# A change to a kernel

A Trainium2 kernel in raw Bass. Each change is traced through the code before it is run; then its result is given, and at the end why.

## The inputs

From the reference program:

~~~python
D_MODEL = 1024
BATCH = 1
SEQ = 256
DEPTH = 1
HEAD_DIM = 64
DIFF_WIDTH = D_MODEL // 2
DIFF_V_DIM = 2 * HEAD_DIM
N_DIFF_HEADS = DIFF_WIDTH // DIFF_V_DIM
MOBA_WIDTH = D_MODEL - DIFF_WIDTH
N_MOBA_HEADS = MOBA_WIDTH // HEAD_DIM
MIX_WIDTH = DIFF_WIDTH + MOBA_WIDTH
DQ_COLS = N_DIFF_HEADS * 2 * HEAD_DIM
DK_COLS = N_DIFF_HEADS * 2 * HEAD_DIM
DV_COLS = N_DIFF_HEADS * DIFF_V_DIM
MQ_COLS = N_MOBA_HEADS * HEAD_DIM
MK_COLS = N_MOBA_HEADS * HEAD_DIM
MV_COLS = N_MOBA_HEADS * HEAD_DIM
IN_WIDTH = DQ_COLS + DK_COLS + DV_COLS + MQ_COLS + MK_COLS + MV_COLS
Q_BLOCK = 128
MOBA_Q_BLOCK = 64
MOBA_BLOCK = 256
MOBA_TOPK = 3
N_BUCKETS = 32
MAX_DISTANCE = 128
N_BIAS_HEADS = N_DIFF_HEADS + N_MOBA_HEADS
N_GROUPS = 4
EXPERTS_PER_GROUP = 8
N_EXPERTS = N_GROUPS * EXPERTS_PER_GROUP
EXPERT_TOPK = 2
EXPERT_FF = D_MODEL // 2
EPS = 1e-6
NEG = -1e30
kernel_name = "hymba_diff_moba_hmoe_block"
_drawn_inputs = setup_inputs
def setup_inputs(seed: int = 0) -> dict:
    key = jax.random.key(seed)
    ks = jax.random.split(key, 24)
    f32 = jnp.float32
    nrm = lambda k, shape, s: jax.random.normal(k, shape, f32) * s
    gain = lambda k, shape: 1.0 + 0.05 * jax.random.normal(k, shape, f32)
    d = D_MODEL
    return {
        "x": nrm(ks[0], (BATCH, SEQ, d), 1.0),
        "c": nrm(ks[1], (BATCH, d), 1.0),
        "w_ada": nrm(ks[2], (DEPTH, d, 6 * d), 0.5 * d ** -0.5),
        "b_ada": nrm(ks[3], (DEPTH, 6 * d), 0.01),
        "pre_mix_gain": gain(ks[4], (DEPTH, d)),
        "post_mix_gain": gain(ks[5], (DEPTH, d)),
        "pre_ffn_gain": gain(ks[6], (DEPTH, d)),
        "post_ffn_gain": gain(ks[7], (DEPTH, d)),
        "w_in": nrm(ks[8], (DEPTH, d, IN_WIDTH), d ** -0.5),
        "lambda_q1": nrm(ks[9], (DEPTH, HEAD_DIM), 0.1),
        "lambda_k1": nrm(ks[10], (DEPTH, HEAD_DIM), 0.1),
        "lambda_q2": nrm(ks[11], (DEPTH, HEAD_DIM), 0.1),
        "lambda_k2": nrm(ks[12], (DEPTH, HEAD_DIM), 0.1),
        "diff_head_gain": gain(ks[13], (DEPTH, DIFF_V_DIM)),
        "w_out": nrm(ks[14], (DEPTH, MIX_WIDTH, d), MIX_WIDTH ** -0.5),
        "rel_bias": nrm(ks[15], (N_BUCKETS, N_BIAS_HEADS), 0.5),
        "w_group": nrm(ks[16], (DEPTH, d, N_GROUPS), d ** -0.5),
        "b_group": nrm(ks[17], (DEPTH, N_GROUPS), 0.01),
        "w_expert": nrm(ks[18], (DEPTH, d, N_EXPERTS), d ** -0.5),
        "b_expert": nrm(ks[19], (DEPTH, N_EXPERTS), 0.01),
        "w_gate": nrm(ks[20], (DEPTH, N_EXPERTS, d, EXPERT_FF), d ** -0.5),
        "w_up": nrm(ks[21], (DEPTH, N_EXPERTS, d, EXPERT_FF), d ** -0.5),
        "w_down": nrm(ks[22], (DEPTH, N_EXPERTS, EXPERT_FF, d), EXPERT_FF ** -0.5),
    }
def setup_inputs(seed=0):
    import zlib
    import numpy as np
    out = dict(_drawn_inputs(seed))
    spreads = {}
    factors = {'post_ffn_gain': 4.15,
     'lambda_q1': 8.0,
     'lambda_k1': 2.767,
     'b_group': 3.262,
     'b_expert': 2.959}
    for name, (base, spread) in spreads.items():
        noise = np.random.default_rng([zlib.crc32(name.encode()), seed]).standard_normal(out[name].shape)
        drawn = base * np.exp(spread * noise) if base else spread * noise
        out[name] = jnp.asarray(drawn.astype(out[name].dtype))
    for name, factor in factors.items():
        out[name] = (out[name] * factor).astype(out[name].dtype)
    return out
~~~

## The kernel

This version passes the check below. Parts that the changes do not touch are left out, as marked.

~~~python
import math
from contextlib import ExitStack
import concourse.bass as bass
from concourse import mybir
P = 128
SEQ, D = 256, 1024
TT = SEQ // P
DC = D // P
HEAD = 64
N_DIFF, N_MOBA = 4, 8
N_BIAS = N_DIFF + N_MOBA
PAIRS = N_DIFF + N_MOBA // 2
N_BUCKETS, MAX_DISTANCE = 32, 128
N_GROUPS, PER_GROUP = 4, 8
N_EXPERTS = N_GROUPS * PER_GROUP
FF = D // 2
FC = FF // P
EPS, NEG = 1e-6, -1e30
LAMBDA_INIT = 0.8 - 0.6 * math.exp(-0.3 * 0)
UW = 2048
RING = 12
AHEAD = 2
UPE = 6
SPLITS = 6
EARLY_SPLITS = 4
SLOTS = 64
PASSES = SEQ // SLOTS
LAST_PAIR = N_EXPERTS // 2 - 1
SPARE = UPE + 3
def prologue_units():
    units = [("first", part, j) for part in (1, 0) for j in range(DC // 2)]
    ada2 = [("ada", a, k) for a in (1, 2) for k in range(DC)]
    between = (2, 3, 3, 3, 4, 1)
    for b in range(6):
        units += [("win", b, 0), ("win", b, 1)]
        units += ada2[:between[b]]
        ada2 = ada2[between[b]:]
    return units + [("wout", u, 0) for u in range(4)]
UNITS = prologue_units()
BASE = len(UNITS)
UNIT_AT = {u: n for n, u in enumerate(UNITS)}
ADA_ORDER = [u for u in UNITS if u[0] == "ada"]
def slot_of(n):
    return n % RING
def uses_of(n):
    return n // RING + 1
def buckets():
# ... lines 48 to 60 left out
def build(nc, x, c, w_ada, b_ada, pre_mix_gain, post_mix_gain, pre_ffn_gain, post_ffn_gain, w_in,
# ... lines 62 to 64 left out
    ALU, ACT, AX = mybir.AluOpType, mybir.ActivationFunctionType, mybir.AxisListType
    ctx = ExitStack()
    with ctx:
        def sb(name, shape, dt=f32, at=ctx):
            return at.enter_context(nc.sbuf_tensor(name, shape, dt))
        def sem(name):
            return ctx.enter_context(nc.semaphore(name))
        W, WL = [], []
        for slot in range(RING):
            with nc.sbuf_tensor(f"W{slot}", [P, UW], f32) as w:
                W.append(w)
            WL.append(sb(f"WL{slot}", [P, UW], f32r))
        X = sb("X", [P, TT, D])
        with nc.sbuf_tensor("Hn", [P, TT, D], f32) as h:
# ... lines 79 to 81 left out
        ident = sb("ident", [P, P])
# ... lines 83 to 87 left out
        gcols = sb("gcols", [P, DC])
        scol = sb("scol", [P, DC])
        shcol = sb("shcol", [P, DC])
        cS = sb("cS", [P, DC])
        st = sb("st", [P, 64])
        epsb = sb("epsb", [P, 1])
# ... lines 94 to 96 left out
        LE = N_EXPERTS + 1
        PG = sb("PG", [P, LE, 4, TT])
        posm = PG[:, :, 0, :].rearrange("p e t -> p t e")
        def gates(part):
            return PG[:, 0:N_EXPERTS, 1 + part, :].rearrange("p e t -> p t e")
# ... lines 102 to 112 left out
        S = sb("S", [P, 2, 2, 3 * P], at=early)
        PT = sb("PT", [P, 2, 3 * P], at=early)
# ... lines 115 to 117 left out
        before = gain[:, 0, 0:P]
        qkT = sb("qkT", [P, 16, SEQ], at=early)
        hT = sb("hT", [P, DC, SEQ], at=early)
        MOD = sb("MOD", [P, 6 * D], at=early)
        cR, gainR = PT[0:DC, 1, 0:P], PT[0:DC, 1, P:2 * P]
        scaleR, shiftR = PT[0:DC, 1, 2 * P:3 * P], PT[0:DC, 0, 2 * P:3 * P]
# ... lines 124 to 127 left out
        WH = [sb(f"WH{slot}", [P, UW], f32r) for slot in range(EARLY_SPLITS)]
        H3 = sb("H3", [P, 3, TT, D], bf16)
        GU = sb("GU", [P, 2 * FF])
        XT = sb("XT", [P, DC, 2, SLOTS], f32r)
        SG = sb("SG", [P, FC * SLOTS])
        HID = sb("HID", [P, FC, SLOTS])
        HT = sb("HT", [P, FC, 2, SLOTS], f32r)
        YH = sb("YH", [P, D], f32r)
        YL = sb("YL", [P, D], f32r)
        OH = sb("OH", [P, 2, TT, 2 * SLOTS], bf16)
        ST = sb("ST", [P, 2, SEQ], f32r)
# ... lines 139 to 141 left out
        PS = ctx.enter_context(nc.psum_tensor("PS", [P, 8, 512], f32))
        OUT = PS[:, 0:4, :].rearrange("p (t n) f -> p t (n f)", t=TT)
        ACC = PS[:, 4:8, :].rearrange("p (t n) f -> p t (n f)", t=TT)
        line_dram = nc.dram_tensor("line_dram", [N_BIAS, 3 * P], f32).ap()
        unit_in = [sem(f"unit_in{s}") for s in range(RING)]
        spare_in = sem("spare_in")
        ada_used, first_used, win_used = sem("ada_used"), sem("first_used"), sem("win_used")
        first_in = [sem(f"first_in{n}") for n in range(DC)]
        c_mm, gain_mm, gcol_ready, scale_mm, scale_ready, shift_mm, shift_ready, hT_act, hT_dve = (
            sem(n) for n in ("c_mm", "gain_mm", "gcol_ready", "scale_mm", "scale_ready", "shift_mm", "shift_ready", "hT_act", "hT_dve"))
        xT_mm = sem("xT_mm")
        c_in, x_in, ada_b_in, ada_b_rest, pre_gain_in, gain_in, tab_in, lam_in = (
            sem(n) for n in ("c_in", "x_in", "ada_b_in", "ada_b_rest", "pre_gain_in", "gain_in", "tab_in", "lam_in"))
        router_in, hgain_in, line_out, toe_in = (sem(n) for n in ("router_in", "hgain_in", "line_out", "toe_in"))
        mod_zero, rest_zero, consts, table_set, pool_step = (sem(n) for n in ("mod_zero", "rest_zero", "consts", "table_set", "pool_step"))
        c_silu, mod_mm, mod_row = (sem(n) for n in ("c_silu", "mod_mm", "mod_row"))
# ... lines 158 to 180 left out
        gained, warm = sem("gained"), sem("warm")
        block = ctx.enter_context(nc.Block())
        def projection_bank(b, half):
            return 4 + half if b == 1 else half
        def value_bank(g):
            return 6 + g % 2 if g < N_DIFF else 6
        def output_chunk(g):
            return g if g < N_DIFF else 4 + g
        CHUNKS = 4
        ON_TENSOR = (2, 3)
        def first_done(part, j):
            before_shift = DC - len(ON_TENSOR)
            if part == 1:
                return 2 * (j + 1) - (len(ON_TENSOR) if 2 * j >= ON_TENSOR[0] else 0)
            return before_shift + 2 * (j + 1) + (CHUNKS - 1 if j == DC // 2 - 1 else 0)
        def by_pairs(eng, pair):
            pair(0)
            with eng.Fori(1, LAST_PAIR) as i:
                pair(i)
            pair(LAST_PAIR)
# ... lines 201 to 211 left out
        def experts_before(i, odd, p):
            return i * 2 + (odd + N_EXPERTS * p)
        def units_before(i, odd, p, u):
            return i * (2 * UPE) + (UPE * odd + u + N_EXPERTS * UPE * p)
        def turn_in_pass(i, odd):
            return odd if isinstance(i, int) and i == 0 else 2
        def ahead(i, odd, u, p):
            return isinstance(i, int) and i == 0 and odd == 0 and u < SPLITS and p == 0
        def is_last(i, odd):
            return isinstance(i, int) and i == LAST_PAIR and odd == 1
# ... lines 222 to 239 left out
        def _(sp):
            def load(n, source):
                k = source.shape[1]
                sp.dma_start(W[slot_of(n)][:].rearrange("p (k f) -> p k f", k=k), source).then_inc(unit_in[slot_of(n)], 16)
            def wait_reader(n):
                kind, a, b = UNITS[n]
                if kind == "first" and a == 1 and 2 * b in ON_TENSOR:
                    sp.wait_ge(scale_mm, 1)
                elif kind == "first":
                    sp.wait_ge(first_used, first_done(a, b))
                elif kind == "ada":
                    sp.wait_ge(ada_used, ADA_ORDER.index(UNITS[n]) + 1)
                elif kind == "win":
                    sp.wait_ge(win_used, 2 * (a + 1))
                else:
                    sp.wait_ge(out_mm, TT)
            for n, (kind, a, b) in enumerate(UNITS):
                if n >= RING:
                    wait_reader(n - RING)
                elif n >= AHEAD:
                    sp.wait_ge(unit_in[n - AHEAD], 16)
                if kind == "first":
                    sp.dma_start(W[n][:, 0:D], w_ada[0, 2 * b * P:(2 * b + 1) * P, a * D:(a + 1) * D]).then_inc(first_in[n], 16)
                    sp.dma_start(W[n][:, D:2 * D], w_ada[0, (2 * b + 1) * P:(2 * b + 2) * P, a * D:(a + 1) * D]).then_inc(unit_in[n], 16)
                elif kind == "ada":
                    load(n, w_ada[0, b * P:(b + 1) * P, a * UW:(a + 1) * UW].rearrange("p (k f) -> p k f", k=1))
                elif kind == "win":
# ... lines 267 to 300 left out
        def _(pool):
            def on_all(row, n):
                return bass.AP(row.tensor, row.offset, [[0, P], [1, n]])
            nc.gpsimd.memset(ones[:], 1.0).then_inc(pool_step, 1)
            nc.gpsimd.memset(epsb[:], EPS).then_inc(consts, 1)
            pool.wait_ge(pool_step, 1)
            nc.gpsimd.affine_select(out=ident[:], in_=ones[:], compare_op=ALU.is_equal, fill=0.0, base=0,
# ... lines 308 to 311 left out
                           allow_small_or_imprecise_dtypes=True).then_inc(consts, 1)
            nc.gpsimd.iota(num32[:], pattern=[[0, TT], [1, N_EXPERTS]], base=-64, channel_multiplier=0,
                           allow_small_or_imprecise_dtypes=True).then_inc(consts, 1)
            nc.gpsimd.memset(MOD[:, 2 * D:], 0.0).then_inc(rest_zero, 1)
            nc.gpsimd.memset(line[:], NEG).then_inc(pool_step, 1)
            pool.wait_ge(pool_step, 2)
            pool.wait_ge(tab_in, 16)
            spread = buckets()
            for lo, hi, b in spread:
                nc.gpsimd.tensor_scalar(line[:, P - 1 + lo:P + hi], ones[0:N_BIAS, 0:1].to_broadcast([N_BIAS, hi - lo + 1]),
                                        tabT[:, b:b + 1], None, ALU.mult).then_inc(table_set, 1)
            pool.wait_ge(table_set, len(spread))
            pool.dma_start(line_dram, line[:]).then_inc(line_out, 16)
            pool.wait_ge(line_out, 16)
            pool.wait_ge(unit_in[slot_of(UNIT_AT["win", 2, 1])], 16 * uses_of(UNIT_AT["win", 2, 1]))
            pool.dma_start(toe[:], bass.AP(line_dram.tensor, 0, [[1, P], [3 * P, N_BIAS], [1, SEQ]])).then_inc(toe_in, 16)
            pool.wait_ge(unit_in[slot_of(UNIT_AT["win", 3, 1])], 16 * uses_of(UNIT_AT["win", 3, 1]))
            with nc.allow_non_contiguous_dma(reason="router columns"):
# ... lines 330 to 388 left out
        def _(act):
            def broadcast(row, n):
                return bass.AP(row.tensor, row.offset, [[0, P], [1, n]])
            with nc.allow_non_contiguous_dma(reason="small columns"):
                act.dma_start(cR, c.rearrange("b (k p) -> (b k) p", p=P)).then_inc(c_in, 16)
                act.dma_start(gainR, pre_mix_gain.rearrange("b (k p) -> (b k) p", p=P)).then_inc(pre_gain_in, 16)
                act.dma_start(scaleR, b_ada[:, D:2 * D].rearrange("b (k p) -> (b k) p", p=P)).then_inc(ada_b_in, 16)
                act.dma_start(shiftR, b_ada[:, 0:D].rearrange("b (k p) -> (b k) p", p=P)).then_inc(ada_b_in, 16)
                act.dma_start(X[:], x[0].rearrange("(t p) d -> p t d", p=P)).then_inc(x_in, 16)
                act.wait_ge(c_mm, 1)
                nc.scalar.activation(cS[:], PS[:, 0, 0:DC], ACT.Silu).then_inc(c_silu, 1)
                act.dma_start(tabT[:], rel_bias.rearrange("b h -> h b")).then_inc(tab_in, 16)
                act.wait_ge(rest_zero, 1)
                act.dma_start(MOD[0:1, 2 * D:], b_ada[:, 2 * D:]).then_inc(ada_b_rest, 16)
                act.wait_ge(gain_mm, 1)
                nc.scalar.copy(gcols[:], PS[:, 1, 0:DC]).then_inc(gcol_ready, 1)
            def root_mean(n, source, squares):
                nc.scalar.activation(squares, source, ACT.Square, accum_out=st[:, n:n + 1]).then_inc(stat_sq, 1)
                act.wait_ge(stat_sq, n + 1)
                nc.scalar.activation(st[:, n:n + 1], st[:, n:n + 1], ACT.Sqrt, bias=epsb[:], scale=1.0 / D).then_inc(stat_std, 1)
            act.wait_ge(x_in, 16)
            act.wait_ge(consts, 1)
            for t in range(TT):
                root_mean(t, X[:, t, :], Hn[:, t, :])
            for t in range(TT):
                act.wait_ge(stat_inv, t + 1)
                nc.scalar.mul(Hn[:, t, :], X[:, t, :], st[:, 48 + t:49 + t]).then_inc(h_ready, 1)
            act.wait_ge(xT_mm, 2 * TT)
            act.wait_ge(scale_ready, 1)
            for chunk in (0, 2):
                act.wait_ge(shift_mm, chunk + 1)
                nc.scalar.copy(shcol[:, 2 * chunk:2 * chunk + 2], PS[:, chunk, 0:2]).then_inc(shift_ready, 1)
                act.wait_ge(shift_ready, chunk // 2 + 1)
                for k in (2 * chunk, 2 * chunk + 1):
                    nc.scalar.activation(hT[:, k, :], PS[:, 4 + chunk, (k % 2) * SEQ:(k % 2 + 1) * SEQ], ACT.Identity,
                                         bias=shcol[:, k:k + 1], scale=scol[:, k:k + 1]).then_inc(hT_act, 1)
            def projection(half):
                b, h = half // 2, half % 2
                act.wait_ge(win_used, half + 1)
                bank = PS[:, projection_bank(b, h), :]
                if b in (2, 5):
                    nc.scalar.copy(Hn[:, h, (b // 3) * 512:(b // 3) * 512 + 512], bank).then_inc(proj_ready, 1)
                else:
                    chunk = {0: 0, 1: 4, 3: 8, 4: 12}[b] + 2 * h
                    bank = PS[:, 2 * h:2 * h + 2, 0:SEQ] if b == 0 else bank.rearrange("p (s t) -> p s t", t=SEQ)
                    nc.scalar.mul(qkT[:, chunk:chunk + 2, :], bank,
                                  HEAD ** -0.5 if b in (0, 3) else 1.0).then_inc(proj_ready, 1)
            def exps(g):
                act.wait_ge(negmax, 2 * (g + 1))
                for m in range(2):
                    for t, cols in ((0, slice(0, P)), (1, slice(P, 3 * P))):
                        col = 16 + 8 * (g % 2) + 2 * t + m
                        nc.scalar.activation(S[:, g % 2, m, cols], S[:, g % 2, m, cols], ACT.Exp,
                                             bias=st[:, col:col + 1],
                                             accum_out=st[:, col + 4:col + 5]).then_inc(exp_ready, 1)
            def transposed(g):
                act.wait_ge(pt_mm, g + 1)
# ... lines 446 to 616 left out
        def _(dve):
            steps = [0]
            def link(ins):
                steps[0] += 1
                ins.then_inc(dve_step, 1)
                dve.wait_ge(dve_step, steps[0])
            def ada(n):
                _, a, k = ADA_ORDER[n]
                at = UNIT_AT[ADA_ORDER[n]]
                dve.wait_ge(unit_in[slot_of(at)], 16 * uses_of(at))
                if n:
                    dve.wait_ge(ada_used, n)
                m = MOD[:, a * UW:(a + 1) * UW]
                nc.vector.scalar_tensor_tensor(m, W[slot_of(at)][:, :], cS[:, k:k + 1], m,
                                               ALU.mult, ALU.add).then_inc(ada_used, 1)
            first_ops = [0]
            def first(part, k, begin, end):
                at = UNIT_AT["first", part, k // 2]
                dve.wait_ge((unit_in if k % 2 else first_in)[at], 16)
                if first_ops[0]:
                    dve.wait_ge(first_used, first_ops[0])
                m = MOD[:, part * D + begin:part * D + end]
                first_ops[0] += 1
                if k == 0:
                    nc.vector.tensor_scalar(m, W[slot_of(at)][:, begin:end], cS[:, k:k + 1], None, ALU.mult).then_inc(first_used, 1)
                    return
                nc.vector.scalar_tensor_tensor(m, W[slot_of(at)][:, (k % 2) * D + begin:(k % 2) * D + end], cS[:, k:k + 1], m,
                                               ALU.mult, ALU.add).then_inc(first_used, 1)
            dve.wait_ge(c_silu, 1)
            for k in range(DC):
                if k not in ON_TENSOR:
                    first(1, k, 0, D)
            def inverse(n):
                dve.wait_ge(stat_std, n + 1)
                nc.vector.reciprocal(st[:, 48 + n:49 + n], st[:, n:n + 1]).then_inc(stat_inv, 1)
            first(0, 0, 0, D)
            inverse(0)
            inverse(1)
            for k in range(1, 4):
                first(0, k, 0, D)
            dve.wait_ge(scale_mm, 1)
            dve.wait_ge(gcol_ready, 1)
            nc.vector.scalar_tensor_tensor(scol[:], PS[:, 2, 0:DC], 1.0, gcols[:], ALU.add, ALU.mult).then_inc(scale_ready, 1)
            for k in range(4, DC - 1):
                first(0, k, 0, D)
            for chunk in range(CHUNKS):
                first(0, DC - 1, chunk * (D // CHUNKS), (chunk + 1) * (D // CHUNKS))
            dve.wait_ge(xT_mm, 2 * TT)
            for chunk in (1, 3):
                dve.wait_ge(shift_mm, chunk + 1)
                link(nc.vector.tensor_copy(shcol[:, 2 * chunk:2 * chunk + 2], PS[:, chunk, 0:2]))
                for k in (2 * chunk, 2 * chunk + 1):
                    nc.vector.tensor_scalar(hT[:, k, :], PS[:, 4 + chunk, (k % 2) * SEQ:(k % 2 + 1) * SEQ],
                                            scol[:, k:k + 1], shcol[:, k:k + 1], ALU.mult, ALU.add).then_inc(hT_dve, 1)
            dve.wait_ge(lam_in, 64)
            link(nc.vector.tensor_tensor(lams[:, 0:2, :], lams[:, 0:2, :], lams[:, 2:4, :], ALU.mult))
            nc.vector.tensor_reduce(st[:, 8:10], lams[:, 0:2, :], AX.X, ALU.add).then_inc(lam_sum, 1)
            dve.wait_ge(ada_b_rest, 16)
            for n in range(8):
                ada(n)
            dve.wait_ge(lam_exp, 1)
            link(nc.vector.tensor_tensor(st[:, 12:13], st[:, 11:12], st[:, 10:11], ALU.subtract))
# ... lines 679 to 681 left out
            dve.wait_ge(toe_in, 16)
            def scores(g):
                if g >= 2:
                    dve.wait_ge(pt_mm, g - 1)
                dve.wait_ge(score_mm, g + 1)
                s0 = 16 + 8 * (g % 2)
                for t, cols, j in ((0, slice(0, P), slice(P - 1, None, -1)), (1, slice(P, 3 * P), slice(2 * P - 1, None, -1))):
                    if g < N_DIFF:
                        bias = toe[:, g:g + 1, j].to_broadcast([P, 2, cols.stop - cols.start])
                    else:
                        h = N_DIFF + 2 * (g - N_DIFF)
                        bias = toe[:, h:h + 2, j]
                    nc.vector.tensor_tensor(S[:, g % 2, :, cols], PS[:, 2:4, cols], bias, ALU.add).then_inc(score_read, 1)
                for t, cols in ((0, slice(0, P)), (1, slice(P, 3 * P))):
                    dve.wait_ge(score_read, 2 * g + 1 + t)
                    nc.vector.tensor_reduce(st[:, s0 + 2 * t:s0 + 2 * t + 2], S[:, g % 2, :, cols], AX.X, ALU.max,
                                            negate=True).then_inc(negmax, 1)
            def probabilities(g):
                dve.wait_ge(exp_ready, 4 * (g + 1))
                s0 = 16 + 8 * (g % 2)
                inv = 32 + 4 * (g % 2)
                link(nc.vector.reciprocal(st[:, inv:inv + 4], st[:, s0 + 4:s0 + 8]))
                if g < N_DIFF:
                    for t in range(2):
                        link(nc.vector.tensor_tensor(st[:, 40 + t:41 + t], st[:, inv + 2 * t + 1:inv + 2 * t + 2], st[:, 13:14], ALU.mult))
                for t, cols in ((0, slice(0, P)), (1, slice(P, 3 * P))):
                    for m in range(2):
                        e = S[:, g % 2, m, cols]
                        r = st[:, inv + 2 * t + m:inv + 2 * t + m + 1]
                        if g < N_DIFF and m == 1:
                            r = st[:, 40 + t:41 + t]
                        ins = nc.vector.tensor_scalar(e, e, r, None, ALU.mult)
                        if g >= N_DIFF:
                            ins.then_inc(prob_ready, 1)
                        elif m == 1:
                            link(ins)
                    if g < N_DIFF:
                        nc.vector.tensor_tensor(S[:, g % 2, 0, cols], S[:, g % 2, 0, cols], S[:, g % 2, 1, cols],
                                                ALU.add).then_inc(prob_ready, 2)
            scores(0)
            probabilities(0)
            for g in range(1, PAIRS):
                scores(g)
                ada(7 + g)
                if g == PAIRS - 1:
                    ada(8 + g)
                probabilities(g)
            dve.wait_ge(rms_ready, 1)
            nc.vector.reciprocal(st[:, 56:64], st[:, 56:64]).then_inc(inv_rms, 1)
            def scale_diff(half):
                dve.wait_ge(rms_mm, half + 1)
                yd = qkT[:, 2 * half:2 * half + 2, :].rearrange("p h t -> p (h t)")
                nc.vector.scalar_tensor_tensor(yd, yd, hgain[:], PS[:, 7, :], ALU.mult, ALU.mult).then_inc(ydiff_ready, 1)
# ... lines 735 to 766 left out
            R = [rt[:, k, :, :] for k in range(10)]
            L = logits[:]
            G, E = L[:, :, 0:N_GROUPS], L[:, :, N_GROUPS:]
# ... lines 770 to 907 left out
        def _(pe):
            def arrived(unit):
                at = UNIT_AT[unit]
                pe.wait_ge(unit_in[slot_of(at)], 16 * uses_of(at))
# ... lines 912 to 921 left out
            column(PS[:, 0, 0:DC], cR, c_in).then_inc(c_mm, 1)
            column(PS[:, 1, 0:DC], gainR, pre_gain_in).then_inc(gain_mm, 1)
            def transpose_h(t, before_h, bank):
                pe.wait_ge(h_ready, before_h + t + 1)
                for half in range(2):
# ... lines 927 to 929 left out
                    last.then_inc(hT_mm, 1)
            def add_rows(out, part, k):
                return nc.tensor.matmul(out, MOD[:, part * D + k * P:part * D + (k + 1) * P], ones[:, 0:1],
                                        start=False, stop=True, skip_group_check=True)
            pe.wait_ge(ada_b_in, 32)
            nc.tensor.matmul(PS[:, 2, 0:DC], scaleR, ident[0:DC, 0:DC], start=True, stop=True)
            pe.wait_ge(c_silu, 1)
            for k in ON_TENSOR:
                at = UNIT_AT["first", 1, k // 2]
                pe.wait_ge((unit_in if k % 2 else first_in)[at], 16)
                for col in range(DC):
                    nc.tensor.matmul(PS[:, 2, col:col + 1], W[slot_of(at)][:, (k % 2) * D + col * P:(k % 2) * D + (col + 1) * P], cS[:, k:k + 1],
                                     start=False, stop=True, skip_group_check=True)
            pe.wait_ge(first_used, first_done(1, DC // 2 - 1))
            for k in range(DC):
                last = add_rows(PS[:, 2, k:k + 1], 1, k)
            last.then_inc(scale_mm, 1)
            for t in range(TT):
                pe.wait_ge(h_ready, t + 1)
                for half in range(2):
                    for k in range(4 * half, 4 * half + 4):
                        last = nc.tensor.transpose(PS[:, 4 + k // 2, (k % 2) * SEQ + t * P:(k % 2) * SEQ + (t + 1) * P],
                                                   Hn[:, t, k * P:(k + 1) * P], ident[:])
                    last.then_inc(xT_mm, 1)
            pe.wait_ge(scale_ready, 1)
            for chunk in range(CHUNKS):
                nc.tensor.matmul(PS[:, chunk, 0:2], shiftR, ident[0:DC, 2 * chunk:2 * chunk + 2], start=True, stop=True)
            for chunk in range(CHUNKS):
                pe.wait_ge(first_used, first_done(0, DC // 2 - 1) - (CHUNKS - 1 - chunk))
                for j in range(2):
                    last = add_rows(PS[:, chunk, j:j + 1], 0, 2 * chunk + j)
                last.then_inc(shift_mm, 1)
            def first_projection():
                for upper in range(2):
                    arrived(("win", 0, upper))
                    w = W[slot_of(UNIT_AT["win", 0, upper])]
                    for s in range(2 * TT):
                        if s >= 2 and not upper:
                            pe.wait_ge(hT_dve if s % 2 else hT_act, 4)
                        for k in range(4 * upper, 4 * upper + 4):
                            if s == 0 and k % 2 == 0:
                                pe.wait_ge(hT_dve if k % 4 else hT_act, 2 * (k // 4) + 2)
                            c0 = (k % 4) * 512 + s * P
                            last = nc.tensor.matmul(PS[:, s, 0:SEQ], w[:, c0:c0 + P], hT[:, k, :],
                                                    start=(k == 0), stop=(k == DC - 1))
                        if upper and s % 2:
                            last.then_inc(win_used, 1)
            def projection(b, half):
                arrived(("win", b, 0))
                arrived(("win", b, 1))
                if b >= 2:
                    pe.wait_ge(proj_ready, 2 * (b - (2 if b == 2 else 1)) + half + 1)
                w = [W[slot_of(UNIT_AT["win", b, k // 4])][:, (k % 4) * 512:(k % 4 + 1) * 512] for k in range(DC)]
                bank = projection_bank(b, half)
                if b in (2, 5):
                    for k in range(DC):
                        last = nc.tensor.matmul(PS[:, bank, :], hT[:, k, half * P:(half + 1) * P], w[k],
                                                start=(k == 0), stop=(k == DC - 1))
                else:
                    for s in range(2):
                        c0 = (2 * half + s) * P
                        for k in range(DC):
                            last = nc.tensor.matmul(PS[:, bank, s * SEQ:(s + 1) * SEQ], w[k][:, c0:c0 + P], hT[:, k, :],
                                                    start=(k == 0), stop=(k == DC - 1))
                last.then_inc(win_used, 1)
# ... lines 995 to 1005 left out
            def score(g):
                if g < N_DIFF:
                    q, k = g, 4 + g
                else:
                    q, k = 8 + g - N_DIFF, 12 + g - N_DIFF
                pe.wait_ge(proj_ready, 4 if g < N_DIFF else 10)
                if g:
                    pe.wait_ge(score_read, 2 * g)
                for t in range(TT):
                    for m in range(2):
                        half = slice(64 * m, 64 * m + 64)
                        last = nc.tensor.matmul(PS[:, 2 + m, (0 if t == 0 else P):(P if t == 0 else 3 * P)],
                                                qkT[half, q, t * P:(t + 1) * P], qkT[half, k, 0:(t + 1) * P],
                                                start=True, stop=True)
                last.then_inc(score_mm, 1)
# ... lines 1021 to 1059 left out
                    pe.wait_ge(ydiff_ready, half)
                nc.tensor.matmul(PS[:, 7, :], ones[:], diag[:, 4 * half:4 * half + 4, :].rearrange("p n q -> p (n q)"),
                                 start=True, stop=True).then_inc(rms_mm, 1)
            first_projection()
            projection(1, 0)
            projection(1, 1)
            projection(2, 0)
            projection(2, 1)
            score(0)
# ... lines 1069 to 1146 left out
            E = N_EXPERTS
# ... lines 1148 to 1262 left out
                def pair(i):
                    for odd in (0, 1):
                        n = experts_before(i, odd, p)
                        turn = turn_in_pass(i, odd)
                        gather(n, odd, turn)
                        if turn:
                            transpose_up(n - 1)
                        if turn or p:
                            prepare(n, odd)
                        if turn == 2:
                            scatter(n - 2, odd)
                        if turn:
                            pe.wait_ge(xt_ready, n + 1)
                            if turn == 1 and not p:
                                pe.wait_ge(scatT_ready, 2)
                            down(n - 1, 1 - odd)
                        gate_up(n, i, odd)
# ... lines 1280 to 1286 left out
_INS = ["x", "c", "w_ada", "b_ada", "pre_mix_gain", "post_mix_gain", "pre_ffn_gain", "post_ffn_gain", "w_in",
        "lambda_q1", "lambda_k1", "lambda_q2", "lambda_k2", "diff_head_gain", "w_out", "rel_bias",
        "w_group", "b_group", "w_expert", "b_expert", "w_gate", "w_up", "w_down"]
_OUT = ((1, 256, 1024), "float32")
def kernel(**inputs):
# ... lines 1292 to 1297 left out
    for name in _INS:
        a = _np.ascontiguousarray(inputs[name])
        arrays[f"in_{name}_dram"] = a
        args.append(nc.dram_tensor(f"in_{name}_dram", a.shape, _mybir.dt.from_np(a.dtype), kind="ExternalInput").ap())
    args.append(nc.dram_tensor("out_0_dram", _OUT[0], _mybir.dt.from_np(_np.dtype(_OUT[1])), kind="ExternalOutput").ap())
# ... lines 1303 to 1306 left out
~~~

## The check

Each version is built for the chip and then run in the instruction-level simulator with its race detector on. The run must end, and the outputs must be finite and agree with the reference within bounds. A version can fail by a data race, a semaphore race, a deadlock, NaN or inf, wrong values, a read of memory that it has not written, or a refusal by the build. The simulator fills memory that was never written with NaN and refuses most reads of bytes that still belong to an earlier tile.

## Change 1, to the kernel above

~~~diff
--- before.py
+++ after.py
@@ -20,6 +20,8 @@
 UW = 2048
 RING = 12
 AHEAD = 2
+IN_FLIGHT = 3
+HALF = 512
 UPE = 6
 SPLITS = 6
 EARLY_SPLITS = 4
@@ -28,13 +30,15 @@
 LAST_PAIR = N_EXPERTS // 2 - 1
 SPARE = UPE + 3
 def prologue_units():
-    units = [("first", part, j) for part in (1, 0) for j in range(DC // 2)]
+    halves = [[("first", part, 2 * half + j) for part in (1, 0) for j in range(2)]
+              + [("win", b, half) for b in range(2)] for half in range(2)]
+    units = halves[0] + halves[1]
     ada2 = [("ada", a, k) for a in (1, 2) for k in range(DC)]
-    between = (2, 3, 3, 3, 4, 1)
-    for b in range(6):
+    between = (4, 3, 4, 5)
+    for b in range(2, 6):
         units += [("win", b, 0), ("win", b, 1)]
-        units += ada2[:between[b]]
-        ada2 = ada2[between[b]:]
+        units += ada2[:between[b - 2]]
+        ada2 = ada2[between[b - 2]:]
     return units + [("wout", u, 0) for u in range(4)]
 UNITS = prologue_units()
 BASE = len(UNITS)
@@ -146,12 +150,14 @@
         unit_in = [sem(f"unit_in{s}") for s in range(RING)]
         spare_in = sem("spare_in")
         ada_used, first_used, win_used = sem("ada_used"), sem("first_used"), sem("win_used")
-        first_in = [sem(f"first_in{n}") for n in range(DC)]
+        first_in = {n: sem(f"first_in{n}") for n, unit in enumerate(UNITS) if unit[0] == "first"}
+        bank_zero = sem("bank_zero")
         c_mm, gain_mm, gcol_ready, scale_mm, scale_ready, shift_mm, shift_ready, hT_act, hT_dve = (
             sem(n) for n in ("c_mm", "gain_mm", "gcol_ready", "scale_mm", "scale_ready", "shift_mm", "shift_ready", "hT_act", "hT_dve"))
         xT_mm = sem("xT_mm")
-        c_in, x_in, ada_b_in, ada_b_rest, pre_gain_in, gain_in, tab_in, lam_in = (
-            sem(n) for n in ("c_in", "x_in", "ada_b_in", "ada_b_rest", "pre_gain_in", "gain_in", "tab_in", "lam_in"))
+        x_in = [sem(f"x_in{t}") for t in range(TT)]
+        c_in, ada_b_in, ada_b_rest, pre_gain_in, gain_in, tab_in, lam_in = (
+            sem(n) for n in ("c_in", "ada_b_in", "ada_b_rest", "pre_gain_in", "gain_in", "tab_in", "lam_in"))
         router_in, hgain_in, line_out, toe_in = (sem(n) for n in ("router_in", "hgain_in", "line_out", "toe_in"))
         mod_zero, rest_zero, consts, table_set, pool_step = (sem(n) for n in ("mod_zero", "rest_zero", "consts", "table_set", "pool_step"))
         c_silu, mod_mm, mod_row = (sem(n) for n in ("c_silu", "mod_mm", "mod_row"))
@@ -186,13 +192,8 @@
             return 6 + g % 2 if g < N_DIFF else 6
         def output_chunk(g):
             return g if g < N_DIFF else 4 + g
-        CHUNKS = 4
         ON_TENSOR = (2, 3)
-        def first_done(part, j):
-            before_shift = DC - len(ON_TENSOR)
-            if part == 1:
-                return 2 * (j + 1) - (len(ON_TENSOR) if 2 * j >= ON_TENSOR[0] else 0)
-            return before_shift + 2 * (j + 1) + (CHUNKS - 1 if j == DC // 2 - 1 else 0)
+        FIRST_DONE = {(1, 0): 2, (1, 1): 6, (0, 0): 10, (0, 1): 15, (1, 2): 19, (1, 3): 23, (0, 2): 27, (0, 3): 32}
         def by_pairs(eng, pair):
             pair(0)
             with eng.Fori(1, LAST_PAIR) as i:
@@ -243,10 +244,10 @@
                 sp.dma_start(W[slot_of(n)][:].rearrange("p (k f) -> p k f", k=k), source).then_inc(unit_in[slot_of(n)], 16)
             def wait_reader(n):
                 kind, a, b = UNITS[n]
-                if kind == "first" and a == 1 and 2 * b in ON_TENSOR:
-                    sp.wait_ge(scale_mm, 1)
-                elif kind == "first":
-                    sp.wait_ge(first_used, first_done(a, b))
+                if kind == "first":
+                    sp.wait_ge(first_used, FIRST_DONE[a, b])
+                    if a == 1:
+                        sp.wait_ge(scale_mm, b // 2 + 1)
                 elif kind == "ada":
                     sp.wait_ge(ada_used, ADA_ORDER.index(UNITS[n]) + 1)
                 elif kind == "win":
@@ -256,11 +257,15 @@
             for n, (kind, a, b) in enumerate(UNITS):
                 if n >= RING:
                     wait_reader(n - RING)
+                    sp.wait_ge(unit_in[slot_of(n - IN_FLIGHT)], 16 * uses_of(n - IN_FLIGHT))
                 elif n >= AHEAD:
                     sp.wait_ge(unit_in[n - AHEAD], 16)
                 if kind == "first":
-                    sp.dma_start(W[n][:, 0:D], w_ada[0, 2 * b * P:(2 * b + 1) * P, a * D:(a + 1) * D]).then_inc(first_in[n], 16)
-                    sp.dma_start(W[n][:, D:2 * D], w_ada[0, (2 * b + 1) * P:(2 * b + 2) * P, a * D:(a + 1) * D]).then_inc(unit_in[n], 16)
+                    at = a * D + b // 2 * HALF
+                    rows = w_ada[0].rearrange("(k p) n -> p k n", p=P)[:, 4 * (b % 2):4 * (b % 2) + 4, at:at + HALF]
+                    for pair, landed in ((0, first_in[n]), (1, unit_in[n])):
+                        sp.dma_start(W[n][:, 2 * pair * HALF:2 * (pair + 1) * HALF].rearrange("p (k f) -> p k f", k=2),
+                                     rows[:, 2 * pair:2 * pair + 2, :]).then_inc(landed, 16)
                 elif kind == "ada":
                     load(n, w_ada[0, b * P:(b + 1) * P, a * UW:(a + 1) * UW].rearrange("p (k f) -> p k f", k=1))
                 elif kind == "win":
@@ -312,6 +317,7 @@
                            allow_small_or_imprecise_dtypes=True).then_inc(consts, 1)
             nc.gpsimd.iota(num32[:], pattern=[[0, TT], [1, N_EXPERTS]], base=-64, channel_multiplier=0,
                            allow_small_or_imprecise_dtypes=True).then_inc(consts, 1)
+            nc.gpsimd.memset(S[:, 0, 0, 0:2 * P], 0.0).then_inc(bank_zero, 1)
             nc.gpsimd.memset(MOD[:, 2 * D:], 0.0).then_inc(rest_zero, 1)
             nc.gpsimd.memset(line[:], NEG).then_inc(pool_step, 1)
             pool.wait_ge(pool_step, 2)
@@ -391,10 +397,11 @@
                 return bass.AP(row.tensor, row.offset, [[0, P], [1, n]])
             with nc.allow_non_contiguous_dma(reason="small columns"):
                 act.dma_start(cR, c.rearrange("b (k p) -> (b k) p", p=P)).then_inc(c_in, 16)
+                for t in range(TT):
+                    act.dma_start(X[:, t, :], x[0, t * P:(t + 1) * P, :]).then_inc(x_in[t], 16)
                 act.dma_start(gainR, pre_mix_gain.rearrange("b (k p) -> (b k) p", p=P)).then_inc(pre_gain_in, 16)
                 act.dma_start(scaleR, b_ada[:, D:2 * D].rearrange("b (k p) -> (b k) p", p=P)).then_inc(ada_b_in, 16)
                 act.dma_start(shiftR, b_ada[:, 0:D].rearrange("b (k p) -> (b k) p", p=P)).then_inc(ada_b_in, 16)
-                act.dma_start(X[:], x[0].rearrange("(t p) d -> p t d", p=P)).then_inc(x_in, 16)
                 act.wait_ge(c_mm, 1)
                 nc.scalar.activation(cS[:], PS[:, 0, 0:DC], ACT.Silu).then_inc(c_silu, 1)
                 act.dma_start(tabT[:], rel_bias.rearrange("b h -> h b")).then_inc(tab_in, 16)
@@ -406,21 +413,20 @@
                 nc.scalar.activation(squares, source, ACT.Square, accum_out=st[:, n:n + 1]).then_inc(stat_sq, 1)
                 act.wait_ge(stat_sq, n + 1)
                 nc.scalar.activation(st[:, n:n + 1], st[:, n:n + 1], ACT.Sqrt, bias=epsb[:], scale=1.0 / D).then_inc(stat_std, 1)
-            act.wait_ge(x_in, 16)
             act.wait_ge(consts, 1)
+            nc.scalar.activation(st[:, 14:15], epsb[:], ACT.Sqrt).then_inc(warm, 1)
             for t in range(TT):
+                act.wait_ge(x_in[t], 16)
                 root_mean(t, X[:, t, :], Hn[:, t, :])
             for t in range(TT):
                 act.wait_ge(stat_inv, t + 1)
                 nc.scalar.mul(Hn[:, t, :], X[:, t, :], st[:, 48 + t:49 + t]).then_inc(h_ready, 1)
             act.wait_ge(xT_mm, 2 * TT)
-            act.wait_ge(scale_ready, 1)
-            for chunk in (0, 2):
-                act.wait_ge(shift_mm, chunk + 1)
-                nc.scalar.copy(shcol[:, 2 * chunk:2 * chunk + 2], PS[:, chunk, 0:2]).then_inc(shift_ready, 1)
-                act.wait_ge(shift_ready, chunk // 2 + 1)
-                for k in (2 * chunk, 2 * chunk + 1):
-                    nc.scalar.activation(hT[:, k, :], PS[:, 4 + chunk, (k % 2) * SEQ:(k % 2 + 1) * SEQ], ACT.Identity,
+            for half in range(2):
+                act.wait_ge(scale_ready, half + 1)
+                act.wait_ge(shift_ready, half + 1)
+                for k in (4 * half, 4 * half + 1):
+                    nc.scalar.activation(hT[:, k, :], PS[:, 4 + k // 2, (k % 2) * SEQ:(k % 2 + 1) * SEQ], ACT.Identity,
                                          bias=shcol[:, k:k + 1], scale=scol[:, k:k + 1]).then_inc(hT_act, 1)
             def projection(half):
                 b, h = half // 2, half % 2
@@ -430,7 +436,7 @@
                     nc.scalar.copy(Hn[:, h, (b // 3) * 512:(b // 3) * 512 + 512], bank).then_inc(proj_ready, 1)
                 else:
                     chunk = {0: 0, 1: 4, 3: 8, 4: 12}[b] + 2 * h
-                    bank = PS[:, 2 * h:2 * h + 2, 0:SEQ] if b == 0 else bank.rearrange("p (s t) -> p s t", t=SEQ)
+                    bank = bank.rearrange("p (s t) -> p s t", t=SEQ)
                     nc.scalar.mul(qkT[:, chunk:chunk + 2, :], bank,
                                   HEAD ** -0.5 if b in (0, 3) else 1.0).then_inc(proj_ready, 1)
             def exps(g):
@@ -630,49 +636,52 @@
                 nc.vector.scalar_tensor_tensor(m, W[slot_of(at)][:, :], cS[:, k:k + 1], m,
                                                ALU.mult, ALU.add).then_inc(ada_used, 1)
             first_ops = [0]
-            def first(part, k, begin, end):
-                at = UNIT_AT["first", part, k // 2]
-                dve.wait_ge((unit_in if k % 2 else first_in)[at], 16)
+            def first(part, k, half, begin=0, end=HALF):
+                at = UNIT_AT["first", part, 2 * half + k // 4]
+                dve.wait_ge((unit_in if k % 4 > 1 else first_in)[at], 16)
                 if first_ops[0]:
                     dve.wait_ge(first_used, first_ops[0])
-                m = MOD[:, part * D + begin:part * D + end]
+                m = MOD[:, part * D + half * HALF + begin:part * D + half * HALF + end]
+                w = W[slot_of(at)][:, k % 4 * HALF + begin:k % 4 * HALF + end]
                 first_ops[0] += 1
                 if k == 0:
-                    nc.vector.tensor_scalar(m, W[slot_of(at)][:, begin:end], cS[:, k:k + 1], None, ALU.mult).then_inc(first_used, 1)
+                    nc.vector.tensor_scalar(m, w, cS[:, k:k + 1], None, ALU.mult).then_inc(first_used, 1)
                     return
-                nc.vector.scalar_tensor_tensor(m, W[slot_of(at)][:, (k % 2) * D + begin:(k % 2) * D + end], cS[:, k:k + 1], m,
-                                               ALU.mult, ALU.add).then_inc(first_used, 1)
+                nc.vector.scalar_tensor_tensor(m, w, cS[:, k:k + 1], m, ALU.mult, ALU.add).then_inc(first_used, 1)
             dve.wait_ge(c_silu, 1)
-            for k in range(DC):
-                if k not in ON_TENSOR:
-                    first(1, k, 0, D)
             def inverse(n):
                 dve.wait_ge(stat_std, n + 1)
                 nc.vector.reciprocal(st[:, 48 + n:49 + n], st[:, n:n + 1]).then_inc(stat_inv, 1)
-            first(0, 0, 0, D)
-            inverse(0)
-            inverse(1)
-            for k in range(1, 4):
-                first(0, k, 0, D)
-            dve.wait_ge(scale_mm, 1)
-            dve.wait_ge(gcol_ready, 1)
-            nc.vector.scalar_tensor_tensor(scol[:], PS[:, 2, 0:DC], 1.0, gcols[:], ALU.add, ALU.mult).then_inc(scale_ready, 1)
-            for k in range(4, DC - 1):
-                first(0, k, 0, D)
-            for chunk in range(CHUNKS):
-                first(0, DC - 1, chunk * (D // CHUNKS), (chunk + 1) * (D // CHUNKS))
-            dve.wait_ge(xT_mm, 2 * TT)
-            for chunk in (1, 3):
-                dve.wait_ge(shift_mm, chunk + 1)
-                link(nc.vector.tensor_copy(shcol[:, 2 * chunk:2 * chunk + 2], PS[:, chunk, 0:2]))
-                for k in (2 * chunk, 2 * chunk + 1):
-                    nc.vector.tensor_scalar(hT[:, k, :], PS[:, 4 + chunk, (k % 2) * SEQ:(k % 2 + 1) * SEQ],
+            for half in range(2):
+                for k in range(DC):
+                    if half or k not in ON_TENSOR:
+                        first(1, k, half)
+                first(0, 0, half)
+                first(0, 1, half)
+                if half == 0:
+                    inverse(0)
+                    inverse(1)
+                first(0, 2, half)
+                dve.wait_ge(scale_mm, half + 1)
+                dve.wait_ge(gcol_ready, 1)
+                four = slice(4 * half, 4 * half + 4)
+                nc.vector.scalar_tensor_tensor(scol[:, four], PS[:, 2, 0:4], 1.0, gcols[:, four], ALU.add, ALU.mult).then_inc(scale_ready, 1)
+                for k in range(3, DC - 1):
+                    first(0, k, half)
+                first(0, DC - 1, half, 0, HALF // 2)
+                first(0, DC - 1, half, HALF // 2, HALF)
+                dve.wait_ge(shift_mm, half + 1)
+                nc.vector.tensor_copy(shcol[:, four], PS[:, 3, 0:4]).then_inc(shift_ready, 1)
+                dve.wait_ge(xT_mm, 2 * TT)
+                dve.wait_ge(shift_ready, half + 1)
+                for k in (4 * half + 2, 4 * half + 3):
+                    nc.vector.tensor_scalar(hT[:, k, :], PS[:, 4 + k // 2, (k % 2) * SEQ:(k % 2 + 1) * SEQ],
                                             scol[:, k:k + 1], shcol[:, k:k + 1], ALU.mult, ALU.add).then_inc(hT_dve, 1)
             dve.wait_ge(lam_in, 64)
             link(nc.vector.tensor_tensor(lams[:, 0:2, :], lams[:, 0:2, :], lams[:, 2:4, :], ALU.mult))
             nc.vector.tensor_reduce(st[:, 8:10], lams[:, 0:2, :], AX.X, ALU.add).then_inc(lam_sum, 1)
             dve.wait_ge(ada_b_rest, 16)
-            for n in range(8):
+            for n in range(6):
                 ada(n)
             dve.wait_ge(lam_exp, 1)
             link(nc.vector.tensor_tensor(st[:, 12:13], st[:, 11:12], st[:, 10:11], ALU.subtract))
@@ -718,14 +727,12 @@
                     if g < N_DIFF:
                         nc.vector.tensor_tensor(S[:, g % 2, 0, cols], S[:, g % 2, 0, cols], S[:, g % 2, 1, cols],
                                                 ALU.add).then_inc(prob_ready, 2)
-            scores(0)
-            probabilities(0)
-            for g in range(1, PAIRS):
+            for g in range(PAIRS):
                 scores(g)
-                ada(7 + g)
-                if g == PAIRS - 1:
-                    ada(8 + g)
+                ada(6 + g)
                 probabilities(g)
+            ada(14)
+            ada(15)
             dve.wait_ge(rms_ready, 1)
             nc.vector.reciprocal(st[:, 56:64], st[:, 56:64]).then_inc(inv_rms, 1)
             def scale_diff(half):
@@ -931,19 +938,49 @@
             def add_rows(out, part, k):
                 return nc.tensor.matmul(out, MOD[:, part * D + k * P:part * D + (k + 1) * P], ones[:, 0:1],
                                         start=False, stop=True, skip_group_check=True)
-            pe.wait_ge(ada_b_in, 32)
-            nc.tensor.matmul(PS[:, 2, 0:DC], scaleR, ident[0:DC, 0:DC], start=True, stop=True)
-            pe.wait_ge(c_silu, 1)
-            for k in ON_TENSOR:
-                at = UNIT_AT["first", 1, k // 2]
-                pe.wait_ge((unit_in if k % 2 else first_in)[at], 16)
-                for col in range(DC):
-                    nc.tensor.matmul(PS[:, 2, col:col + 1], W[slot_of(at)][:, (k % 2) * D + col * P:(k % 2) * D + (col + 1) * P], cS[:, k:k + 1],
-                                     start=False, stop=True, skip_group_check=True)
-            pe.wait_ge(first_used, first_done(1, DC // 2 - 1))
-            for k in range(DC):
-                last = add_rows(PS[:, 2, k:k + 1], 1, k)
-            last.then_inc(scale_mm, 1)
+            def scale_columns(half):
+                if half == 0:
+                    pe.wait_ge(ada_b_in, 32)
+                nc.tensor.matmul(PS[:, 2, 0:4], scaleR, ident[0:DC, 4 * half:4 * half + 4], start=True, stop=True)
+                if half == 0:
+                    pe.wait_ge(c_silu, 1)
+                    at = UNIT_AT["first", 1, 0]
+                    pe.wait_ge(unit_in[at], 16)
+                    for k in ON_TENSOR:
+                        for col in range(4):
+                            nc.tensor.matmul(PS[:, 2, col:col + 1], W[at][:, k * HALF + col * P:k * HALF + (col + 1) * P], cS[:, k:k + 1],
+                                             start=False, stop=True, skip_group_check=True)
+                pe.wait_ge(first_used, FIRST_DONE[1, 2 * half + 1])
+                for col in range(4):
+                    last = add_rows(PS[:, 2, col:col + 1], 1, 4 * half + col)
+                last.then_inc(scale_mm, 1)
+            def shift_columns(half):
+                pe.wait_ge(scale_ready, half + 1)
+                nc.tensor.matmul(PS[:, 3, 0:4], shiftR, ident[0:DC, 4 * half:4 * half + 4], start=True, stop=True)
+                for chunk in range(2):
+                    pe.wait_ge(first_used, FIRST_DONE[0, 2 * half + 1] - 1 + chunk)
+                    for col in (2 * chunk, 2 * chunk + 1):
+                        last = add_rows(PS[:, 3, col:col + 1], 0, 4 * half + col)
+                last.then_inc(shift_mm, 1)
+            def clear(bank):
+                zero = S[:, 0, 0, 0:2 * P].bitcast(bf16)
+                nc.tensor.matmul(PS[:, bank, :], zero[:, 0:P], zero, start=True, stop=True)
+            def half_projection(b, upper, slices):
+                arrived(("win", b, upper))
+                w = W[slot_of(UNIT_AT["win", b, upper])]
+                for s in slices:
+                    for k in range(4 * upper, 4 * upper + 4):
+                        if s == 0 and k % 2 == 0:
+                            pe.wait_ge(hT_dve if k % 4 else hT_act, 2 * upper + 2)
+                        c0 = (k % 4) * 512 + s * P
+                        last = nc.tensor.matmul(PS[:, projection_bank(b, s // 2), (s % 2) * SEQ:(s % 2 + 1) * SEQ], w[:, c0:c0 + P], hT[:, k, :],
+                                                start=False, stop=True, skip_group_check=True)
+                    if upper and s % 2:
+                        last.then_inc(win_used, 1)
+            scale_columns(0)
+            pe.wait_ge(bank_zero, 1)
+            clear(0)
+            clear(1)
             for t in range(TT):
                 pe.wait_ge(h_ready, t + 1)
                 for half in range(2):
@@ -951,29 +988,16 @@
                         last = nc.tensor.transpose(PS[:, 4 + k // 2, (k % 2) * SEQ + t * P:(k % 2) * SEQ + (t + 1) * P],
                                                    Hn[:, t, k * P:(k + 1) * P], ident[:])
                     last.then_inc(xT_mm, 1)
-            pe.wait_ge(scale_ready, 1)
-            for chunk in range(CHUNKS):
-                nc.tensor.matmul(PS[:, chunk, 0:2], shiftR, ident[0:DC, 2 * chunk:2 * chunk + 2], start=True, stop=True)
-            for chunk in range(CHUNKS):
-                pe.wait_ge(first_used, first_done(0, DC // 2 - 1) - (CHUNKS - 1 - chunk))
-                for j in range(2):
-                    last = add_rows(PS[:, chunk, j:j + 1], 0, 2 * chunk + j)
-                last.then_inc(shift_mm, 1)
-            def first_projection():
-                for upper in range(2):
-                    arrived(("win", 0, upper))
-                    w = W[slot_of(UNIT_AT["win", 0, upper])]
-                    for s in range(2 * TT):
-                        if s >= 2 and not upper:
-                            pe.wait_ge(hT_dve if s % 2 else hT_act, 4)
-                        for k in range(4 * upper, 4 * upper + 4):
-                            if s == 0 and k % 2 == 0:
-                                pe.wait_ge(hT_dve if k % 4 else hT_act, 2 * (k // 4) + 2)
-                            c0 = (k % 4) * 512 + s * P
-                            last = nc.tensor.matmul(PS[:, s, 0:SEQ], w[:, c0:c0 + P], hT[:, k, :],
-                                                    start=(k == 0), stop=(k == DC - 1))
-                        if upper and s % 2:
-                            last.then_inc(win_used, 1)
+            shift_columns(0)
+            half_projection(0, 0, range(4))
+            clear(4)
+            clear(5)
+            scale_columns(1)
+            half_projection(1, 0, range(3))
+            shift_columns(1)
+            half_projection(1, 0, [3])
+            half_projection(0, 1, range(4))
+            half_projection(1, 1, range(4))
             def projection(b, half):
                 arrived(("win", b, 0))
                 arrived(("win", b, 1))
@@ -1060,9 +1084,6 @@
                     pe.wait_ge(ydiff_ready, half)
                 nc.tensor.matmul(PS[:, 7, :], ones[:], diag[:, 4 * half:4 * half + 4, :].rearrange("p n q -> p (n q)"),
                                  start=True, stop=True).then_inc(rms_mm, 1)
-            first_projection()
-            projection(1, 0)
-            projection(1, 1)
             projection(2, 0)
             projection(2, 1)
             score(0)
~~~

### Trace

1. The hunks, in order.
 - Constants IN_FLIGHT=3 and HALF=512.
 - Unit order: `first` units carry 512 columns, and `win` 0 and 1 move between them.
 - Semaphores: `first_in` becomes a dict, `bank_zero` is new, `x_in` becomes a list.
 - FIRST_DONE replaces `first_done`.
 - SP: `wait_reader`, an in-flight wait, new `first` DMAs.
 - Pool: memset of S, incrementing `bank_zero`.
 - ACT: `x` loads per t, a warm Sqrt into st[:,14:15], hT by halves, an evacuation view.
 - DVE: `first` by half, scol/shcol from banks 2 and 3, six early `ada`, then one per g.
 - PE: `scale_columns`, `shift_columns`, `clear`, `half_projection` on banks 0, 1, 4, 5.

2. Unit numbering. Units 0-5 are first(1,0), (1,1), (0,0), (0,1), win(0,0), win(1,0). Units 6-11 are first(1,2), (1,3), (0,2), (0,3), win(0,1), win(1,1). Then win 2 at 12-13, ada 14-17, win 3 at 18-19, ada 20-22, win 4 at 23-24, ada 25-28, win 5 at 29-30, ada 31-35, wout 36-39. BASE stays 40. All `first` units have n < 12, so `W[n]` and `unit_in[n]` are valid, and `first_in` has keys 0-3 and 6-9.

3. Does FIRST_DONE match the DVE order? Half 0, part 1 runs k=0,1,4,5,6,7, counts 1-6, so (1,0)=2 and (1,1)=6. Part 0 runs k=0..3 as 7-10, k=4..6 as 11-13, and the split k=7 as 14 and 15: (0,0)=10, (0,1)=15. Half 1 part 1 is 16-23: 19 and 23. Part 0 is 24-27, 28-30, 31, 32: 27 and 32. All eight agree.

4. Do the DMA layouts match the reads? Unit (a,b) holds rows k=4*(b%2)..+3, columns a*D+(b//2)*512. `first` reads `k % 4 * HALF` of unit 2*half+k//4 and waits on `first_in` for k%4 of 0 or 1, else `unit_in`, as the two DMAs increment. PE reads k=2,3 of unit 0, the second DMA, after `pe.wait_ge(unit_in[at], 16)`. In half 1 no k is skipped. The values agree.

5. Can SP stall for ever? n=12 needs first_used 2 and scale_mm 1; n=16 needs win_used 2, given by half_projection(0,1), whose unit 10 was loaded already; n=17 needs 4, from unit 11. The added wait is for unit n-3, already issued by SP, with 16*uses_of (n=15: unit 12, slot 0, value 32). For the adas, the six early ones reach unit 21, whose slot 9 needs first_used 32. ada(7) at g=1 is unit 25, behind unit 24, which needs win_used 6 from projection 2. ada(11) at g=5 is unit 31, behind unit 30, which needs win_used 8; score 4 already demands `proj_ready` 10. No cycle shows in the printed lines.

6. hT by halves. ACT writes k=0,1 then 4,5; DVE writes 2,3 then 6,7. `half_projection` waits 2*upper+2 on each counter at s=0, so 2 then 4; the call with `[3]` follows one that waited. Does DVE read scol safely without its own wait? DVE waits `shift_mm` half+1, and PE increments it only after `scale_ready` half+1. That orders it.

7. Banks 2 and 3. scale_columns(1) restarts bank 2 after shift_columns(0) waited `scale_ready` 1, after DVE's read. shift_columns(1) restarts bank 3 after `scale_ready` 2; DVE waited `shift_ready` 1 before the instruction that increments it. The first part of each shift waits for count 14 or 31, covering columns 0:256 of that half. Ordered.

8. Accumulation after `clear`. The operand is 256 fp32 viewed as 512 bf16, zeroed by Pool and waited on through `bank_zero`; output is one full bank with start=True. The Trainium skill's PSUM page says such a matmul clears the written-bits of the bank and sets those of its columns, so later start=False matmuls add onto zero. The two column halves of a bank can thus interleave. Values are sound.

9. Who still reads the banks when `clear` overwrites them? Banks 4 and 5 hold the transposes of k=0..3; clear(4) and clear(5) follow half_projection(0,0), which waited hT_act 2 and hT_dve 2. Both closed. Bank 0 was read by Silu, and scale_columns(0) waits `c_silu` 1. Closed.

10. Bank 1 holds the gain columns: `column(PS[:, 1, 0:DC], gainR, pre_gain_in).then_inc(gain_mm, 1)`. ACT reads them with `nc.scalar.copy(gcols[:], PS[:, 1, 0:DC]).then_inc(gcol_ready, 1)`. Is clear(1) behind `gcol_ready`? PE's waits between the gain matmul and clear(1) are `ada_b_in` 32, `c_silu` 1, `unit_in[0]` 16, `first_used` 6 and `bank_zero` 1.
 - `c_silu` comes from the ACT instruction before the copy, so it says nothing of the copy.
 - `first_used` 6 comes from DVE, which up to there waited only for `c_silu`, the weight loads and its own counts; its `dve.wait_ge(gcol_ready, 1)` stands later, after first(0,2).
 - `bank_zero` comes from Pool before `rest_zero`, and ACT's copy itself waits for `rest_zero`.
 - The `h_ready` and `scale_ready` waits on PE, which would cover it, stand after clear(1).

11. Could unseen lines order it? Lines 912-921 precede the gain matmul, so no completed copy of that matmul's result can be waited on there. Lines 308-311 of Pool precede `bank_zero`; a wait for the copy there would hang, since the copy needs the later `rest_zero`. The old code had its first later bank 1 write after `pe.wait_ge(scale_ready, 1)`, which followed `gcol_ready`; that cover does not reach the new line. So the 512-column PE write to bank 1 and the ACT read of columns 0:8 are unordered. The PSUM page of the Trainium skill also calls such a pair on one bank and quadrant a collision.

12. Remaining places. The warm Sqrt reads epsb after `consts` 1, the epsb memset's own increment. Other uses of `warm` and st column 14 are partly left out and cannot be judged. X[:, t] is waited on per t. Pool's S memset precedes DVE's first write of S, since score(0) on PE follows the clears.

13. Weighing. Arithmetic, counts and slot reuse hold. The one fault is clear(1) against the gcols copy. In time the copy probably comes first, because first_used 6 waits for two 1 MiB loads, so values would likely be right; but nothing orders the pair, and a race detector should report it.

Verdict before the run: it fails with a data race (chance of passing: 8 in 100).

### Result

The version failed with a data race.

~~~text
PsumBankConflict: PSUM bank conflict (core 0): PE WRITE(PS) and the earlier Activation READ(PS) both use PSUM bank 1, partitions 0-31, and nothing orders them: the earlier instruction is Activation instruction #10 and engine PE is only synchronized with Activation instructions through #7.
Prior Instruction I-1056 : ACT TensorCopy wait:S[gain_mm]>=1 out=[dt.float32@gcols_set:[[8, 128], [1, 8]]] in=[dt.float32@PS_set+512:[[4096, 128], [1, 8]]]  update:S[gcol_ready]++1
Current Instruction I-3576 :  PE Matmult out=[dt.float32@PS_set+512:[[4096, 128], [1, 512]]] in=[dt.bfloat16@S_set:[[3072, 128], [1, 512]], dt.bfloat16@S_set:[[3072, 128], [1, 128]]] start_tensor_calc=True stop_tensor_calc=True tile_size=(128, 128) tile_position=(0, 0) 
~~~

## Trying a fix

Step 10 found this fault. The message's `PE Matmult` I-3576, 512 columns at `PS_set+512`, is `clear(1)`; the prior ACT `TensorCopy` I-1056, instruction #10, is the `gcols` copy. PE is synchronized with ACT only through #7, so `gcol_ready` must be waited on before `clear(1)`.

~~~diff
--- before.py
+++ after.py
@@ -981,4 +981,5 @@
             pe.wait_ge(bank_zero, 1)
             clear(0)
+            pe.wait_ge(gcol_ready, 1)
             clear(1)
             for t in range(TT):
~~~

The copy itself raises `gcol_ready`, so `clear(1)` then follows the read. The copy needs `gain_mm`, already issued by PE, and `rest_zero`, which Pool raises after `bank_zero` with no printed wait on PE between. No cycle is therefore expected, and no count changes. Banks 0, 4 and 5 already have their covers. What remains is a second fault hidden so far, above all the extra `warm` write to st column 14, whose other uses are left out. Chance of passing: 87 in 100.

The patched version passed the check.

The run confirms that one wait closes the race, with no deadlock and no second fault that the check reports; the patched version was not run on a chip. It cures the fault and gives up only the overlap of `clear(1)` with the copy, since PE's next wait, `h_ready`, already follows that copy. "must be waited on before `clear(1)`" is too strong: moving `clear(1)` below the transposes, behind `h_ready`, would order it too.

## Why change 1 failed

The rule, from the Trainium skill's PSUM page, is that two engines must be ordered whenever they touch one bank and quadrant. Before the change, `pe.wait_ge(scale_ready, 1)` protected bank 1, because DVE raises that count only after `gcol_ready`. An overlap on trn2 raises `PSUM_COLLISION` and can return wrong data, so a run on a chip could end with an error or wrong values; this was not run on one.

The trace in hindsight. The verdict was right. Steps 10 and 11 decided it, and both hold: they listed PE's five waits before `clear(1)`, followed `c_silu`, `first_used` and `bank_zero` to their sources, and contrasted the old cover. They did not follow `ada_b_in` and `unit_in`, but those come from loads that the code issues without waiting for the copy, so the conclusion stands.

Recounted and agreeing: units 12 to 39, the eight FIRST_DONE values up to 32, `16*uses_of` of 32 at n=15, and `first_used` 6.

Step 11 touched left-out lines but excluded them by argument. Step 13's guess that "the copy probably comes first" is borne out for the simulated run, since the message calls the read earlier. Step 12 left the other uses of `warm` and st column 14 open; the patched version keeps those lines and passed, so the check does not object to them.

To carry over. When a change adds or moves a matmul that writes any part of a PSUM bank, find the last read or write of that bank and quadrant by each other engine, and follow PE's preceding waits to their sources to see that one of them is raised only once that access is complete.
